# A change to a kernel

A Trainium2 kernel in raw Bass. Each change is traced through the code before it is run; then its result is given, and at the end why.

## The inputs

From the reference program:

~~~python
D_MODEL = 1024
BATCH = 1
SEQ = 512
DEPTH = 2
HGRN_HEADS = 4
HGRN_KEY = 128
HGRN_VAL = 128
HGRN_KW = HGRN_HEADS * HGRN_KEY
HGRN_VW = HGRN_HEADS * HGRN_VAL
HGRN_CHUNK = 64
POOL_WINDOWS = (2, 4, 8, 16)
POOL_GROUP = 128
POOL_WIDTH = POOL_GROUP * len(POOL_WINDOWS)
FOX_HEADS = 16
FOX_HEAD_DIM = 64
FOX_WIDTH = FOX_HEADS * FOX_HEAD_DIM
FOX_BLOCK = 128
EVEN_IN = 2 * HGRN_KW + 2 * HGRN_VW + 2 * POOL_WIDTH
EVEN_MIX = HGRN_VW + POOL_WIDTH
ODD_IN = 4 * FOX_WIDTH + FOX_HEADS
N_EVEN = (DEPTH + 1) // 2
N_ODD = DEPTH // 2
EPS = 1e-6
N_MIXERS = 3
CHUNK = 64
D_FF = 2816
LN_EPS = 1e-5
NORM_EPS = 1e-6
DN_ALPHA = (2 * DEPTH) ** 0.25
DN_BETA = (8 * DEPTH) ** -0.25
GLA_HEADS = 4
GLA_DK = D_MODEL // (2 * GLA_HEADS)
GLA_DV = D_MODEL // GLA_HEADS
GLA_KEY = GLA_HEADS * GLA_DK
GLA_VAL = GLA_HEADS * GLA_DV
GLA_RANK = 16
GLA_TAU = 16.0
GLA_SPLITS = (GLA_KEY, GLA_KEY, GLA_VAL, GLA_VAL, GLA_RANK)
RET_HEADS = 4
RET_DK = D_MODEL // RET_HEADS
ROPE_BASE = 10000.0
def setup_inputs(seed=0):
    out = dict(first_inputs(seed))
    for name, value in second_inputs(seed + 1).items():
        if name != "x":
            out[name + "_2"] = value
    return out
def setup_inputs(seed=0):
    import zlib
    import numpy as np
    out = dict(_drawn_inputs(seed))
    spreads = {}
    factors = {'hgrn_lb': 6.727,
     'hgrn_onorm_g': 6.816,
     'pool_scale': 7.462,
     'fox_qnorm_g': 8.0,
     'fox_knorm_g': 8.0,
     'gla_b_gate_2': 6.227,
     'gla_norm_g_2': 8.0,
     'ret_norm_g_2': 8.0}
    for name, (base, spread) in spreads.items():
        noise = np.random.default_rng([zlib.crc32(name.encode()), seed]).standard_normal(out[name].shape)
        drawn = base * np.exp(spread * noise) if base else spread * noise
        out[name] = __import__('jax').numpy.asarray(drawn.astype(out[name].dtype))
    for name, factor in factors.items():
        out[name] = (out[name] * factor).astype(out[name].dtype)
    return out
~~~

## The kernel

This version passes the check below. Parts that the changes do not touch are left out, as marked.

~~~python
from collections import defaultdict
from contextlib import ExitStack
import numpy as np
import concourse.bass as bass
from concourse import mybir
F32 = mybir.dt.float32
F32R = mybir.dt.float32r
I32 = mybir.dt.int32
ALU = mybir.AluOpType
ACT = mybir.ActivationFunctionType
AX = mybir.AxisListType.X
MULT, ADD, SUB, MAX, MIN = ALU.mult, ALU.add, ALU.subtract, ALU.max, ALU.min
P = 128
T = 512
NT = T // P
D = 1024
KD = D // P
# ... lines 18 to 21 left out
NH = 4
# ... lines 23 to 31 left out
    at, out = 0, {}
# ... lines 33 to 77 left out
    for stage in ("ffn00", "gla", "ffn01", "ffn10", "ret", "ffn11"):
# ... lines 79 to 102 left out
    where, before, last = [], [], {}
    for n, (stage, what, i) in enumerate(PIECES):
# ... lines 105 to 119 left out
    def up(self):
        self.n += 1
        return self.k.sem(self.name), 1
    def at(self):
        return self.k.sem(self.name), self.n
# ... lines 125 to 127 left out
    stage, _, what = name.partition("_")
# ... lines 129 to 139 left out
    def up(self, name, key, step=1):
        self.count[signal(name)] += step
        self.table[name, key] = self.count[signal(name)]
        return self.sem(name), step
    def at(self, name, key):
        assert not self.known or (name, key) in self.known, (name, key)
        return self.sem(name), self.known.get((name, key), 1)
# ... lines 147 to 149 left out
        at, size = COLS[name]
# ... lines 151 to 163 left out
    stage, what, i = PIECES[n]
# ... lines 165 to 180 left out
        at = {"qf": 0, "vg": 1024, "ub": 2048}[what] + i * P
# ... lines 182 to 203 left out
    at = i * 256 + (P if what == "b" else 0)
# ... lines 205 to 214 left out
    k.nc.gpsimd.tensor_tensor(raw, raw, k.gate[:].unsqueeze(1).broadcast_to((P, 2, D)), MULT
                              ).then_inc(*k.up("gated", n))
def scalar_piece(k, n):
    if gated(n):
        k.nc.scalar.wait_ge(*k.at("gated", n))
    else:
        k.nc.scalar.wait_ge(*k.at(f"loaded{buffer(n)}", n))
    if BEFORE[n] is not None:
        k.nc.scalar.wait_ge(*k.at("used", BEFORE[n]))
    k.nc.scalar.activation(k.hi(n), k.w_raw[:, buffer(n), :], ACT.Copy).then_inc(*k.up("w_hi", n))
def vector_piece(k, n):
    k.nc.vector.wait_ge(*k.at("w_hi", n))
    k.nc.vector.tensor_tensor(k.lo(n), k.w_raw[:, buffer(n), :], k.hi(n).bitcast(F32), SUB
                              ).then_inc(*k.up("w_lo", n))
def three(k, out, ws, wl, xs, xl, first, last):
    k.nc.tensor.matmul(out, ws, xs, start=first, stop=False)
    k.nc.tensor.matmul(out, ws, xl, start=False, stop=False)
    return k.nc.tensor.matmul(out, wl, xs, start=False, stop=last)
def project_step(k, n, kk, c, b):
    w = slice(kk * 256 + c * P, kk * 256 + (c + 1) * P)
    return three(k, k.bank[b][:], k.hi(n)[:, w], k.lo(n)[:, w], k.h_hi[:, kk, :], k.h_lo[:, kk, :],
                 kk == 0, kk == KD - 1)
def project_pair(k, n, b0, b1):
    for kk in range(KD):
        project_step(k, n, kk, 0, b0)
        ins = project_step(k, n, kk, 1, b1)
    return ins
def project_one(k, n, c, b):
    for kk in range(KD):
        ins = project_step(k, n, kk, c, b)
    return ins
def half_step(k, n, kk, c, b, half):
# ... lines 247 to 254 stand in the diff
            ins = half_step(k, n, kk, c, b, half)
    return ins
def project_tokens(k, n, o, t, c0=0, width=256):
    x = slice(t * P, (t + 1) * P)
    for kk in range(KD):
        w = slice(kk * 256 + c0, kk * 256 + c0 + width)
        k.nc.tensor.matmul(o, k.h_hi[:, kk, x], k.hi(n)[:, w], start=kk == 0, stop=False)
        k.nc.tensor.matmul(o, k.h_lo[:, kk, x], k.hi(n)[:, w], start=False, stop=False)
        ins = k.nc.tensor.matmul(o, k.h_hi[:, kk, x], k.lo(n)[:, w], start=False, stop=kk == KD - 1)
    return ins
def flip(i, b):
    return b ^ 4 if i == 0 else b
HALF = [slice(0, 256), slice(256, 512)]
OUTS = [(t, c) for t in range(NT) for c in range(2)]
def out_part(k, n, j, c, first, last, hi, lo):
    t, half = OUTS[j]
    x, w, o = slice(t * P, (t + 1) * P), slice(c * D + half * T, c * D + (half + 1) * T), k.bank[4 + j % 4][:]
    k.nc.tensor.matmul(o, hi[:, c, x], k.hi(n)[:, w], start=first, stop=False)
    k.nc.tensor.matmul(o, lo[:, c, x], k.hi(n)[:, w], start=False, stop=False)
    return k.nc.tensor.matmul(o, hi[:, c, x], k.lo(n)[:, w], start=False, stop=last)
def tensor_out(k, n, ready, free, order=(0, 1), hi=None, lo=None):
    pe = k.nc.tensor
    hi, lo = (k.oh_hi, k.oh_lo) if hi is None else (hi, lo)
    pe.wait_ge(*k.at("w_lo", n))
    pe.wait_ge(*k.at(*ready[0]))
    for j in range(4):
        pe.wait_ge(*k.at(*free[j]))
        out_part(k, n, j, order[0], True, False, hi, lo)
    pe.wait_ge(*k.at(*ready[1]))
    for j in range(8):
        if j >= 4:
            pe.wait_ge(*k.at("acc", (n, j - 4)))
            out_part(k, n, j, order[0], True, False, hi, lo)
        ins = out_part(k, n, j, order[1], False, True, hi, lo)
# ... lines 289 to 329 left out
    t, half = OUTS[j]
# ... lines 331 to 333 left out
        ins = k.nc.vector.scalar_tensor_tensor(dst, dst, ALPHA, b, MULT, ADD)
    else:
        ins = k.nc.vector.scalar_tensor_tensor(dst, b, 1.0, dst, MULT, ADD)
# ... lines 337 to 346 left out
def tensor_turn_tile(k, B, t, turn):
    pe, half = k.nc.tensor, t // 2
    pe.wait_ge(*k.at(*turn(t)))
    for j in range(KD):
        if t == 2 and j % 2 == 0:
            pe.wait_ge(*k.at("h_lo", (B, 0, j // 2)))
        at = (j % 2) * 256 + (t % 2) * P
        o, x = k.bank[j // 2][:, at:at + P], k.acc[:, t, j * P:(j + 1) * P]
        if B in MODULATED:
            ins = pe.matmul(o, x, k.diag4[:, t, :], start=True, stop=True)
        else:
            ins = pe.transpose(o, x, k.ident)
        if t % 2 == 1 and j % 2 == 1:
            ins.then_inc(*k.up("turned", (B, half, j // 2)))
# ... lines 361 to 420 left out
        ins = ve.tensor_tensor(k.h_lo[:, j, x], k.val[:, j % 4, x], k.h_hi[:, j, x].bitcast(F32), SUB)
# ... lines 422 to 445 left out
    ve, s, t, half = k.nc.vector, k.stat[:, j // 2, :], j // 2, j % 2
# ... lines 447 to 469 left out
def vector_exit(k, B, n, alpha=False, between=None):
# ... lines 471 to 487 left out
    if between is not None:
        vector_piece(k, between)
    if B != "end":
        vector_features(k, B, 1)
def gpsimd_norm(k, B, before):
    po = k.nc.gpsimd
    l, m = NORM[B]
    if before:
        po.wait_ge(*k.at(*before))
    po.dma_start(k.lng[:], k.a["ln_g_2"][l, m].partition_broadcast(P)).then_inc(*k.up("ln_rows", B, 16))
    po.dma_start(k.lnb[:], k.a["ln_b_2"][l, m].partition_broadcast(P)).then_inc(*k.up("ln_rows", B, 16))
MODULATED = {"even": 0, "odd": 1}
NORM = {"gla": (0, 0), "ffn01": (0, 1), "ffn10": (0, 2), "ret": (1, 0), "ffn11": (1, 1), "end": (1, 2)}
STREAM = {"even": lambda t: ("diag", ("even", t)), "odd": lambda t: ("diag", ("odd", t)),
          "ffn00": lambda t: ("acc", (AT["odd", "out", 3], 2 * t + 1)),
          "gla": lambda t: ("norm", ("gla", t)), "ffn01": lambda t: ("norm", ("ffn01", t)),
          "ffn10": lambda t: ("norm", ("ffn10", t)), "ret": lambda t: ("norm", ("ret", t)),
          "ffn11": lambda t: ("norm", ("ffn11", t))}
LAST = {"odd": AT["even", "out", NH - 1], "ffn00": AT["odd", "out", 3], "gla": AT["ffn00", "o", ROUNDS - 1],
        "ffn01": AT["gla", "out", NH - 1], "ffn10": AT["ffn01", "o", ROUNDS - 1],
        "ret": AT["ffn10", "o", ROUNDS - 1], "ffn11": AT["ret", "ob", NH - 1],
        "end": AT["ffn11", "o", ROUNDS - 1]}
FFN_NEXT = {"ffn00": "gla", "ffn01": "ffn10", "ffn10": "ret", "ffn11": "end"}
HEAD = {S: [n for n, p in enumerate(PIECES) if p[0] == S][0:2]
        for S in ("even", "odd", "ffn00", "gla", "ffn01", "ffn10", "ret", "ffn11")}
def ffn_oh(k, stage, r):
    return (k.oh_hi, k.oh_lo) if r % 2 == 0 else (k.f_oh_hi[stage], k.f_oh_lo[stage])
def ffn_bank(r):
    return 4 if r == 0 else 0
def tensor_ffn(k, stage):
    pe, B = k.nc.tensor, FFN_NEXT[stage]
    n_a, n_b = HEAD[stage]
    pe.wait_ge(*k.at("w_lo", n_a))
# ... lines 521 to 530 stand in the diff
        for s, what in enumerate("ab"):
            n = AT[stage, what, r]
            pe.wait_ge(*k.at("w_lo", n))
            if r > 1:
                pe.wait_ge(*k.at("f_h", (stage, r - 1, s)))
            project_pair(k, n, 2 * s, 2 * s + 1).then_inc(*k.up("used", n))
        if r < ROUNDS - 1:
            hi, lo = ffn_oh(k, stage, r - 1)
            free = evacuated(AT[stage, "o", r - 2]) if r > 1 else [("f_h", (stage, 0, j // 2)) for j in range(4)]
            tensor_out(k, AT[stage, "o", r - 1], [("oh_lo", (stage, r - 1, 0)), ("oh_lo", (stage, r - 1, 1))], free,
                       hi=hi, lo=lo)
    r = ROUNDS - 1
    tensor_exit(k, B, AT[stage, "o", r], [("oh_lo", (stage, r, 0)), ("oh_lo", (stage, r, 1))],
                evacuated(AT[stage, "o", r - 2]), STREAM.get(B), [("f_h", (stage, r, 0)), ("f_h", (stage, r, 1))],
                x=ffn_oh(k, stage, r), n0=AT[stage, "o", r - 1],
                ready0=[("oh_lo", (stage, r - 1, 0)), ("oh_lo", (stage, r - 1, 1))], x0=ffn_oh(k, stage, r - 1))
def ffn_ring(n):
    return ([m for m in range(n + 1, len(PIECES)) if SLOT[m] < SLOTS] + [None] * SLOTS)[SLOTS - 1]
def scalar_ffn(k, stage):
    sc, B = k.nc.scalar, FFN_NEXT[stage]
    sc.preload_act_table(ACT.Silu)
    scalar_piece(k, AT[stage, "a", 1])
    for r in range(ROUNDS):
        for s, what in enumerate("ab"):
            n, c = AT[stage, what, r], ffn_bank(r) + 2 * s
            sc.wait_ge(*k.at("used", n))
            sc.activation(k.f_s[stage][:, s, :], k.bank[c][:], ACT.Silu).then_inc(*k.up("f_silu", (stage, r, s)))
            if r == ROUNDS - 1 and s == 1:
                sc.preload_act_table_set(EXP_LN)
            if s == 0:
                scalar_next(k, n)
            sc.wait_ge(*k.at("f_h", (stage, r, s)))
            if r >= 2:
# ... lines 564 to 573 left out
def vector_next(k, n):
    if ffn_ring(n) is not None:
        vector_piece(k, ffn_ring(n))
# ... lines 577 to 584 left out
def vector_ffn(k, stage):
    ve, B = k.nc.vector, FFN_NEXT[stage]
    vector_piece(k, AT[stage, "a", 1])
    for r in range(ROUNDS):
# ... lines 589 to 600 left out
        if r < ROUNDS - 1:
            vector_piece(k, AT[stage, "o", r])
# ... lines 603 to 635 left out
        at, n = k.vec[name], m.shape[0]
        sp.dma_start(k.vrow[at:at + n, 0, :], m).then_inc(*k.up("vec", 0, 16))
    for name, m in (("qnorm", a["fox_qnorm_g"]), ("knorm", a["fox_knorm_g"])):
        for half in range(2):
            at = k.vec[name]
            sp.dma_start(k.vrow[at:at + 1, 0, half * DH:(half + 1) * DH], m).then_inc(*k.up("vec", 0, 16))
    for m, at in ((a["ln_g_2"], 0), (a["ln_b_2"], 48)):
# ... lines 643 to 673 left out
def gpsimd_first(k, n):
# ... lines 675 to 677 left out
    po.tensor_tensor(w3, w3, k.cond[:].unsqueeze(2).broadcast_to((P, KD, 256)), MULT).then_inc(*k.pool.up())
    for half in (1024, 512):
# ... lines 680 to 684 left out
def vector_first(k, n):
# ... lines 686 to 690 left out
    for kk in range(1, KD):
        ve.wait_ge(*k.dve.at())
        ins = ve.scalar_tensor_tensor(x, w[:, kk * 256:(kk + 1) * 256], k.cond[:, kk:kk + 1], x, MULT, ADD)
        ins.then_inc(*(k.dve.up() if kk < KD - 1 else k.up("first_rows", n)))
def tensor_first(k, n, b):
    pe = k.nc.tensor
    if by_tensor(n):
        pe.wait_ge(*k.at(f"first{n % RING}", n))
        for c in range(2):
            o = k.bank[b][:, 2 * n + c:2 * n + c + 1]
            for kk in range(KD):
                w = slice(kk * 256 + c * P, kk * 256 + (c + 1) * P)
                ins = pe.matmul(o, k.first_w[:, n % RING, w], k.cond[:, kk:kk + 1], start=kk == 0, stop=kk == KD - 1)
# ... lines 704 to 714 left out
def tensor_start(k):
# ... lines 716 to 719 left out
        ins = pe.transpose(k.bank[0][:, g * P:(g + 1) * P], k.vrow[:, g, :], k.ident)
# ... lines 721 to 725 left out
    tensor_turn_tile(k, "even", 0, STREAM["even"])
    tensor_turn_tile(k, "even", 1, STREAM["even"])
# ... lines 728 to 753 left out
        ins = ve.tensor_tensor(k.lbt[:, 4 * r:4 * r + 4], x[r], k.lb[:], SUB)
# ... lines 755 to 768 left out
def vector_start(k):
# ... lines 770 to 791 left out
    vector_piece(k, AT["even", "qf", 0])
    vector_features(k, "even", 0)
    vector_features(k, "even", 1)
    vector_piece(k, AT["even", "vg", 0])
def even_pieces(i):
    late = i == NH - 1
    return (AT["even", "qf", i], AT["even", "vg", i], AT["even", "ub", i],
            AT["even", "out", i - 1] if 0 < i < NH - 1 else None, late)
# ... lines 800 to 810 left out
def sync_even(k):
    for i in range(NH):
        n_qf, n_vg, n_ub, n_out, late = even_pieces(i)
# ... lines 814 to 819 left out
def gpsimd_ada(k, i, j):
# ... lines 821 to 824 left out
    po.tensor_tensor(w3, w3, k.cond[:].unsqueeze(2).broadcast_to((P, KD, P)), MULT).then_inc(*k.pool.up())
    for half in (512, 256):
# ... lines 827 to 832 left out
def gpsimd_even(k):
# ... lines 834 to 837 left out
    for i in range(NH):
        n_qf, n_vg, n_ub, n_out, late = even_pieces(i)
# ... lines 840 to 847 left out
        if late:
# ... lines 849 to 886 left out
def tensor_even_values(k, n, half, bk):
    for t in (2 * half, 2 * half + 1):
        ins = project_tokens(k, n, k.bank[bk[2]][:, t * P:(t + 1) * P], t, 0, P)
    if half == 1:
        ins.then_inc(*k.up("e_v_done", 0))
    for kk in range(KD):
        ins = half_step(k, n, kk, 1, bk[3], half)
    return ins
def tensor_even(k):
    pe, S = k.nc.tensor, "even"
    for i in range(NH):
        n_qf, n_vg, n_ub, n_out, late = even_pieces(i)
        bk = [flip(i, b) for b in range(8)]
        pe.wait_ge(*k.at("w_lo", n_qf))
        if i == 0:
            project_half(k, S, n_qf, 0, (bk[0], bk[1]))
            tensor_turn_tile(k, S, 2, STREAM[S])
            tensor_turn_tile(k, S, 3, STREAM[S])
# ... lines 905 to 907 left out
            project_half(k, S, n_qf, 1, (bk[0], bk[1])).then_inc(*k.up("used", n_qf))
# ... lines 909 to 931 left out
        for m in range(KD):
# ... lines 933 to 947 left out
        pe.wait_ge(*k.at("e_keep", (i, KD - 1)))
# ... lines 949 to 955 left out
        if late:
            n = AT[S, "out", i - 1]
            tensor_out(k, n, [("oh_lo", (S, i - 1, 1)), ("oh_lo", (S, i - 1, 0))],
                       [("e_cross_copied", i)] * 2 + [("e_keep", (i, KD - 2)), ("e_keep", (i, KD - 1))], order=(1, 0))
# ... lines 960 to 965 left out
    tensor_exit(k, "odd", n, [("oh_lo", (S, NH - 1, 1)), ("oh_lo", (S, NH - 1, 0))],
                evacuated(AT[S, "out", NH - 2])[0:3] + [("mod", (1, "gate"))], STREAM["odd"], [("e_rs", NH - 1)],
                order=(1, 0))
def scalar_even(k):
    sc, S = k.nc.scalar, "even"
    sc.wait_ge(*k.at("first_cols", FIRST - 1))
    for i in range(NH):
        n_qf, n_vg, n_ub, n_out, late = even_pieces(i)
        f, lb, oml = k.s_kend[:], k.lb[:, i:i + 1], k.oml[:, i:i + 1]
        bank = [k.bank[flip(i, b)][:] for b in range(8)]
# ... lines 976 to 982 left out
        sc.activation(f, bank[1], ACT.Exp, scale=-1.0).then_inc(*k.act.up())
# ... lines 984 to 1003 left out
        if not late:
# ... lines 1005 to 1016 left out
        if late:
# ... lines 1018 to 1021 left out
        sc.activation(rs, bank[3], ACT.Ln, scale=1.0 / P, bias=k.eps[:, 0:1]).then_inc(*k.act.up())
# ... lines 1023 to 1039 left out
def vector_even(k):
    ve, S = k.nc.vector, "even"
    for i in range(NH):
        n_qf, n_vg, n_ub, n_out, late = even_pieces(i)
        f = k.s_kend[:]
        bank = [k.bank[flip(i, b)][:] for b in range(8)]
        if i:
            vector_piece(k, n_vg)
        if n_out is not None:
            vector_piece(k, n_out)
# ... lines 1050 to 1072 left out
        vector_piece(k, n_ub)
# ... lines 1074 to 1076 left out
        if not late:
            vector_piece(k, AT[S, "qf", i + 1])
        ve.wait_ge(*k.at("e_zero", 0))
        vector_level(k, i, 0)
        for m in range(KD):
# ... lines 1082 to 1101 left out
        if late:
            vector_piece(k, AT[S, "out", i - 1])
            vector_piece(k, AT[S, "out", i])
# ... lines 1105 to 1118 left out
    vector_piece(k, HEAD["odd"][0])
    vector_piece(k, HEAD["odd"][1])
# ... lines 1121 to 1173 left out
def tensor_spread(k, l, banks, free):
    pe = k.nc.tensor
    pe.wait_ge(*k.at("spread", l))
    for c in range(2):
        pe.wait_ge(*k.at(*free[c]))
        pe.matmul(k.bank[banks[c]][:], k.ones, k.val[:, c, :], start=True, stop=True).then_inc(*k.up("spreaded", (l, c)))
def vector_spread(k, l, B):
# ... lines 1181 to 1184 left out
    ve.tensor_tensor(v, k.ident.unsqueeze(1).broadcast_to((P, KD, P)),
                     k.mod[:, l, 16:24].unsqueeze(2).broadcast_to((P, KD, P)), MULT).then_inc(*k.up("spread", l))
def scalar_spread(k, l, banks, B, before=None):
# ... lines 1188 to 1190 left out
    for c in range(2):
        sc.wait_ge(*k.at("spreaded", (l, c)))
        sc.activation(k.gate[:, c * T:(c + 1) * T], k.bank[banks[c]][:], ACT.Copy).then_inc(*k.up("gate", B))
# ... lines 1194 to 1230 left out
        ins = k.nc.tensor.matmul(k.bank[b + e][:, 0:w], k.o_qn[rows, pair, t * P:w], k.o_kn[rows, pair, 0:w],
                                 start=True, stop=True)
    ins.then_inc(*k.up("o_scores", (i, n)))
def tensor_turn(k, i, n):
    t, pair, w = fox_unit(n)
    pe, z = k.nc.tensor, n % 3
    pe.wait_ge(*k.at("o_exp", (i, n)))
    if n:
        pe.wait_ge(*k.at("o_PT", (i, n - 1, 1)))
    else:
        pe.wait_ge(*k.at("o_silu", (i, 1)))
    for e in range(2):
        for j in range(t + 1):
            ins = pe.transpose(k.bank[flip(i, e)][:, j * P:(j + 1) * P], k.o_S[:, z, e, j * P:(j + 1) * P], k.ident)
        ins.then_inc(*k.up("o_turned", (i, n, e)))
def tensor_fox_values(k, i, n):
    t, pair, w = fox_unit(n)
    pe, ob = k.nc.tensor, flip(i, 2 + t % 2)
    if pair == 0:
        pe.wait_ge(*(k.at("o_out", (i, t - 2)) if t >= 2 else k.at("o_norm", (i, "k", 1))))
    pe.wait_ge(*k.at("o_v_copied", (i, 1)))
    for e in range(2):
        pe.wait_ge(*k.at("o_PT", (i, n, e)))
        col = (2 * pair + e) * DH
        for j in range(t + 1):
            ins = pe.matmul(k.bank[ob][:, col:col + DH], k.o_PT[:, e, j * P:(j + 1) * P],
                            k.o_v[:, j, col:col + DH], start=j == 0, stop=j == t)
    ins.then_inc(*k.up("o_values", (i, n)))
def tensor_odd(k):
    pe, S = k.nc.tensor, "odd"
    for i in range(4):
        n_q, n_k, n_v, n_g, n_o = odd_pieces(i)
        bk = [flip(i, b) for b in range(8)]
        pe.wait_ge(*k.at("w_lo", n_q))
        if i == 0:
# ... lines 1266 to 1275 stand in the diff
            tensor_narrow(k, S, 3)
        else:
            pe.wait_ge(*k.at("o_PT", (i - 1, 7, 1)))
            project_pair(k, n_q, 0, 1).then_inc(*k.up("used", n_q))
            pe.wait_ge(*k.at("o_out", (i - 1, 3)))
            pe.wait_ge(*k.at("w_lo", n_k))
            project_pair(k, n_k, 2, 3).then_inc(*k.up("used", n_k))
        for hh in range(4):
            pe.wait_ge(*k.at("o_row", (i, hh)))
            if hh >= 2:
                pe.wait_ge(*k.at("o_bias", (i, hh - 2)))
            elif i:
                pe.wait_ge(*k.at("acc", (n_o - 5, 4 + hh)))
            else:
                pe.wait_ge(*k.at("gate", S))
            pe.matmul(k.bank[bk[4 + hh % 2]][:], k.ones[0:FOX_H, :], k.o_row[:, hh % 2, :], start=True, stop=True
                      ).then_inc(*k.up("o_spread", (i, hh)))
        pe.wait_ge(*k.at("o_bias", (i, 3)))
        tensor_head_norm(k, i, "q", bk[4])
        pe.wait_ge(*k.at("w_lo", n_v))
        for t in range(NT):
            b = 6 + t // 2
            if t % 2 == 0:
                pe.wait_ge(*(k.at("acc", (n_o - 5, b)) if i else k.at("o_fl", 0)))
            ins = project_tokens(k, n_v, k.bank[bk[b]][:, (t % 2) * 256:(t % 2 + 1) * 256], t)
            if t == 1:
                ins.then_inc(*k.up("o_half", n_v))
        ins.then_inc(*k.up("used", n_v))
        for c in range(2):
            pe.wait_ge(*k.at("o_ln", (i, "q", c)))
        tensor_head_norm(k, i, "k", bk[4])
        pe.wait_ge(*k.at("w_lo", n_g))
# ... lines 1308 to 1332 left out
        else:
            tensor_exit(k, "ffn00", n_o, ready, free, STREAM["ffn00"], [("o_PT", (3, 7, 1)), ("o_out", (3, 3))])
def scalar_odd(k):
    sc, S = k.nc.scalar, "odd"
    for i in range(4):
        n_q, n_k, n_v, n_g, n_o = odd_pieces(i)
        bk = [flip(i, b) for b in range(8)]
        if i:
            scalar_piece(k, n_k)
# ... lines 1342 to 1356 left out
        sc.wait_ge(*k.at("used", n_k))
# ... lines 1358 to 1397 left out
def vector_odd(k):
    ve, S = k.nc.vector, "odd"
    for i in range(4):
        n_q, n_k, n_v, n_g, n_o = odd_pieces(i)
        bk = [flip(i, b) for b in range(8)]
        if i:
            vector_piece(k, n_k)
# ... lines 1405 to 1415 left out
        vector_piece(k, n_v)
# ... lines 1417 to 1423 left out
        vector_piece(k, n_g)
        vector_head_norm(k, i, "k", k.o_kn, k.vc("knorm", 0), bk[2])
        vector_piece(k, n_o)
# ... lines 1427 to 1460 left out
        vector_piece(k, n_o + 1)
        if i == 3:
            vector_piece(k, HEAD["ffn00"][1])
# ... lines 1464 to 1483 left out
        ins = k.nc.tensor.matmul(k.bank[b][:, o * P:(o + 1) * P], kend[:, j * P:(j + 1) * P], rhs,
                                 start=True, stop=True)
# ... lines 1486 to 1490 left out
def tensor_diag(k, kk, qq, b):
    for j in range(NT):
        ins = k.nc.tensor.matmul(k.bank[b][:, j * P:(j + 1) * P], kk[:, j * P:(j + 1) * P],
# ... lines 1494 to 1501 left out
        ins = k.nc.tensor.matmul(k.bank[b][:, j * P:T], v[:, j, c * P:(c + 1) * P],
                                 ST[:, j * 640:j * 640 + T - j * P], start=j == 0, stop=j == NT - 1)
# ... lines 1504 to 1521 left out
def tensor_narrow(k, stage, b):
    k.nc.tensor.wait_ge(*k.at("narrow_lo", stage))
    hi, lo = narrow_views(k)
    for kk in range(KD):
        ins = three(k, k.bank[b][:], hi[:, kk, :], lo[:, kk, :], k.h_hi[:, kk, :], k.h_lo[:, kk, :],
                    kk == 0, kk == KD - 1)
    ins.then_inc(*k.up("narrow", stage))
def scalar_log_sigmoid(k, tmp, xb, key):
    sc = k.nc.scalar
    sc.activation(tmp, xb, ACT.Abs).then_inc(*k.act.up())
    sc.wait_ge(*k.act.at())
    sc.activation(tmp, tmp, ACT.Exp, scale=-1.0).then_inc(*k.act.up())
    sc.wait_ge(*k.act.at())
    sc.activation(tmp, tmp, ACT.Ln, bias=k.eps[0:tmp.shape[0], 2:3]).then_inc(*k.up("softplus", key))
def vector_log_sigmoid(k, out, tmp, xb, key):
    k.nc.vector.wait_ge(*k.at("softplus", key))
    k.nc.vector.scalar_tensor_tensor(out, xb, 0.0, tmp, MIN, SUB).then_inc(*k.dve.up())
def gla_pieces(i):
    last = i == NH - 1
    return (AT["gla", "qk", i], AT["gla", "v", i], AT["gla", "r", i],
            AT["gla", "out", i - 1] if 0 < i < NH - 1 else None, last)
def gla_banks(i):
    return 2 if i == NH - 1 else 6
def tensor_gla_values(k, i, tiles):
    n = AT["gla", "v", i]
    for t in tiles:
        o = k.bank[(6 if i == 0 else 4) + t // 2][:, (t % 2) * 256:(t % 2 + 1) * 256]
        ins = project_tokens(k, n, o, t)
        if t == 1:
            ins.then_inc(*k.up("g_v01", i))
        if t == NT - 1:
            ins.then_inc(*k.up("used", n))
def tensor_gla(k):
    pe, S = k.nc.tensor, "gla"
    for i in range(NH):
        n_qk, n_v, n_r, n_out, late = gla_pieces(i)
        b_o = gla_banks(i)
        pe.wait_ge(*k.at("w_lo", n_qk))
        if i == 0:
# ... lines 1561 to 1570 stand in the diff
            pe.wait_ge(*k.at("g_low", 0))
        else:
            pe.wait_ge(*k.at("g_rs_ln", i - 1))
            project_pair(k, n_qk, 0, 1).then_inc(*k.up("used", n_qk))
            pe.wait_ge(*k.at("g_silu", i - 1))
        pe.wait_ge(*k.at("g_wg", i))
        pe.matmul(k.bank[2][:], k.g_wg[:], k.low[:], start=True, stop=True).then_inc(*k.up("g_gate", i))
        if i:
            pe.wait_ge(*k.at("w_lo", n_v))
            pe.wait_ge(*k.at("g_cross_copied", i - 1))
            tensor_gla_values(k, i, range(NT))
        if n_out is not None:
            free = [("g_v_copied", (i, 0)), ("g_v_copied", (i, 1)), ("g_x2", (i - 1, 0)), ("g_x2", (i - 1, 1))]
            tensor_out(k, n_out, [("oh_lo", (S, i - 1, 0)), ("oh_lo", (S, i - 1, 1))], free)
        pe.wait_ge(*k.at("w_lo", n_r))
        pe.wait_ge(*k.at("g_x", i))
        project_pair(k, n_r, 2, 3).then_inc(*k.up("used", n_r))
        pe.wait_ge(*k.at("g_ex", i))
        pe.wait_ge(*k.at("g_v_copied", (i, 1)))
        pe.wait_ge(*k.at("g_k", i))
        if n_out is not None:
            pe.wait_ge(*k.at("acc", (n_out, 5)))
        tensor_cross(k, k.g_q0, k.g_kend, k.g_ex, 4, 5).then_inc(*k.up("g_cross", i))
        if n_out is not None:
            pe.wait_ge(*k.at("acc", (n_out, 7)))
        elif i:
            pe.wait_ge(*k.at("g_x2", (i - 1, 1)))
        tensor_diag(k, k.g_kinv, k.g_qd, 6).then_inc(*k.up("g_diag", (i, 0)))
        tensor_diag(k, k.g_k64, k.g_qd, 7).then_inc(*k.up("g_diag", (i, 1)))
        pe.wait_ge(*k.at("g_cross_copied", i))
        pe.wait_ge(*k.at("g_keep", (i, 1)))
        if late:
            pe.wait_ge(*k.at("g_silu", i))
        for c in range(2):
            tensor_values(k, b_o + c, k.g_v, c, k.g_ST).then_inc(*k.up("g_values", (i, c)))
        pe.wait_ge(*k.at("g_q", i))
        for c in range(2):
            pe.wait_ge(*k.at("g_sq", (i, c)))
            ins = pe.matmul(k.bank[0][:], k.ones, k.g_sq[:, c, :], start=c == 0, stop=c == 1)
        ins.then_inc(*k.up("g_sum", i))
        if late:
            free = [("g_cross_copied", i)] * 2 + [("g_keep", (i, 1))] * 2
            tensor_out(k, AT[S, "out", i - 1], [("oh_lo", (S, i - 1, 0)), ("oh_lo", (S, i - 1, 1))], free)
    n = AT[S, "out", NH - 1]
    tensor_exit(k, "ffn01", n, [("oh_lo", (S, NH - 1, 0)), ("oh_lo", (S, NH - 1, 1))],
                evacuated(AT[S, "out", NH - 2]), STREAM["ffn01"], [("g_rs_ln", NH - 1), ("g_x2", (NH - 1, 1))])
def scalar_gla(k):
    sc, S = k.nc.scalar, "gla"
    s16 = 1.0 / 16.0
    sc.wait_ge(*k.at("g_zero", 0))
    sc.preload_act_table_set(EXP_LN)
    for i in range(NH):
        n_qk, n_v, n_r, n_out, late = gla_pieces(i)
        b_o = gla_banks(i)
        qk, v = (4, 6) if i == 0 else (0, 4)
        if i:
# ... lines 1627 to 1634 stand in the diff
        sc.activation(k.g_x[:], k.bank[2][:], ACT.Identity, bias=k.vc("b_gate", i)).then_inc(*k.up("g_x", i))
        sc.wait_ge(*k.at("g_x", i))
        scalar_log_sigmoid(k, k.g_E[:, 0, :], k.g_x[:], (S, i))
        sc.wait_ge(*k.at("used", n_qk))
        sc.activation(k.g_q[:], k.bank[qk][:], ACT.Copy, scale=P ** -0.5).then_inc(*k.up("g_q", i))
        sc.activation(k.g_k[:], k.bank[qk + 1][:], ACT.Copy).then_inc(*k.up("g_k", i))
        sc.wait_ge(*k.at("g_cum", i))
        sc.activation(k.g_E[:, 0, :], k.g_c64[:], ACT.Exp, scale=s16).then_inc(*k.up("g_E", (i, 0)))
        sc.activation(k.g_E[:, 1, :], k.g_c64[:], ACT.Exp, scale=-s16).then_inc(*k.up("g_E", (i, 1)))
        sc.activation(k.g_E[:, 2, :], k.g_c128[:], ACT.Exp, scale=s16).then_inc(*k.up("g_E", (i, 2)))
        sc.wait_ge(*k.at("g_d", (i, 0)))
        sc.activation(k.g_d[:, 0, :], k.g_d[:, 0, :], ACT.Exp, scale=s16).then_inc(*k.up("g_D", (i, 0)))
        sc.wait_ge(*k.at("g_d", (i, 1)))
        sc.activation(k.g_d[:, 1, :], k.g_d[:, 1, :], ACT.Exp, scale=s16).then_inc(*k.up("g_D", (i, 1)))
        sc.activation(k.g_edge[:], tile_view(k.g_c128[:])[:, :, P - 1], ACT.Exp, scale=s16
                      ).then_inc(*k.up("g_edge", i))
        if i:
            sc.wait_ge(*k.at("g_values", (i - 1, 1)))
        for c in range(2):
# ... lines 1654 to 1660 stand in the diff
            scalar_piece(k, AT[S, "out", i - 1])
        sc.wait_ge(*k.at("g_cross", i))
        scalar_cross(k, k.g_ST[:], 4, 5).then_inc(*k.up("g_cross_copied", i))
        sc.wait_ge(*k.at("used", n_r))
        if i:
            sc.wait_ge(*k.at("g_out", (i - 1, 1)))
        for c in range(2):
            sc.activation(k.g_r[:, c, :], k.bank[2 + c][:], ACT.Silu).then_inc(*k.up("g_silu", i))
        sc.preload_act_table_set(EXP_LN)
        for c in range(2):
            sc.wait_ge(*k.at("g_values", (i, c)))
            sc.activation(k.g_sq[:, c, :], k.bank[b_o + c][:], ACT.Square).then_inc(*k.up("g_sq", (i, c)))
        if late:
            scalar_piece(k, AT[S, "out", i])
        sc.wait_ge(*k.at("g_sum", i))
        sc.activation(k.g_rs[:], k.bank[0][:], ACT.Ln, scale=1.0 / 256, bias=k.eps[:, 0:1]
                      ).then_inc(*k.up("g_rs_ln", i))
        sc.wait_ge(*k.at("g_rs_ln", i))
        sc.activation(k.g_rs[:], k.g_rs[:], ACT.Exp, scale=-0.5).then_inc(*k.up("g_rs", i))
        if i:
            sc.wait_ge(*k.at("used", AT[S, "out", i - 1]))
        for c in range(2):
            sc.wait_ge(*k.at("g_out", (i, c)))
            scalar_split(k, c, k.g_r[:, c, :], (S, i, c))
    scalar_piece(k, HEAD["ffn01"][0])
    scalar_piece(k, HEAD["ffn01"][1])
    scalar_exit(k, "ffn01")
def vector_gla(k):
    ve, S = k.nc.vector, "gla"
    ve.wait_ge(*k.at("used", LAST[S]))
    ve.memset(k.g_ST[:], 0.0).then_inc(*k.up("g_zero", 0))
    for i in range(NH):
        n_qk, n_v, n_r, n_out, late = gla_pieces(i)
        b_o = gla_banks(i)
        if i:
            vector_piece(k, n_v)
        if n_out is not None:
# ... lines 1698 to 1703 stand in the diff
            ve.wait_ge(*k.at("g_edge", i - 1))
        ve.tensor_tensor_scan(k.g_c64[:], k.const("reset64"), k.g_l[:], 0.0, MULT, ADD).then_inc(*k.dve.up())
        ve.tensor_tensor_scan(k.g_c128[:], k.const("reset128"), k.g_l[:], 0.0, MULT, ADD).then_inc(*k.up("g_cum", i))
        ve.wait_ge(*k.at("g_E", (i, 0)))
        ve.wait_ge(*k.at("g_q", i))
        if i:
            ve.wait_ge(*k.at("g_diag", (i - 1, 1)))
        ve.tensor_tensor(k.g_qd[:], k.g_q[:], k.g_E[:, 0, :], MULT)
        ve.wait_ge(*k.at("g_E", (i, 1)))
        ve.wait_ge(*k.at("g_k", i))
        ve.tensor_tensor(k.g_kinv[:], k.g_k[:], k.g_E[:, 1, :], MULT)
        ve.wait_ge(*k.at("g_E", (i, 2)))
        if i:
            ve.wait_ge(*k.at("g_cross", i - 1))
        ve.tensor_tensor(k.g_q0[:], k.g_q[:], k.g_E[:, 2, :], MULT).then_inc(*k.dve.up())
        c8, c4 = tile_view(k.g_c64[:], 64), tile_view(k.g_c128[:])
        ve.wait_ge(*k.at("g_cum", i))
        ve.tensor_tensor(tile_view(k.g_d[:, 0, :], 64), c8[:, :, 63:64].broadcast_to((P, 8, 64)), c8, SUB
                         ).then_inc(*k.up("g_d", (i, 0)))
        ve.tensor_tensor(tile_view(k.g_d[:, 1, :]), c4[:, :, P - 1:P].broadcast_to((P, NT, P)), c4, SUB
                         ).then_inc(*k.up("g_d", (i, 1)))
        ve.wait_ge(*k.at("g_D", (i, 0)))
# ... lines 1726 to 1732 stand in the diff
        vector_piece(k, AT[S, "out", i - 1] if late else AT[S, "qk", i + 1])
        ve.wait_ge(*k.at("g_edge", i))
        ve.wait_ge(*k.dve.at())
        vector_cross(k, k.g_q0, k.g_edge, k.g_ex).then_inc(*k.up("g_ex", i))
        ve.wait_ge(*k.at("g_diag", (i, 0)))
        if i:
            ve.wait_ge(*k.at("g_values", (i - 1, 1)))
        vector_keep(k, k.g_ST[:], k.const("chunk_causal"), 6).then_inc(*k.up("g_keep", (i, 0)))
        ve.wait_ge(*k.at("g_diag", (i, 1)))
        ve.wait_ge(*k.at("g_keep", (i, 0)))
        vector_keep(k, k.g_ST[:], k.const("level", 6 * P, P), 7).then_inc(*k.up("g_keep", (i, 1)))
        if late:
            vector_piece(k, AT[S, "out", i])
            for j in range(8):
                vector_out(k, AT[S, "out", i - 1], j)
        ve.wait_ge(*k.at("g_rs", i))
        for c in range(2):
            ve.scalar_tensor_tensor(k.g_sq[:, c, :], k.bank[b_o + c][:], k.vc("gla_g", c), k.g_rs[:], MULT, MULT
                                    ).then_inc(*k.up("g_x2", (i, c)))
            ve.wait_ge(*k.at("g_x2", (i, c)))
            ve.wait_ge(*k.at("g_silu", i))
            ve.tensor_tensor(k.g_r[:, c, :], k.g_r[:, c, :], k.g_sq[:, c, :], MULT).then_inc(*k.up("g_out", (i, c)))
            vector_split(k, c, k.g_r[:, c, :], (S, i, c))
    vector_piece(k, HEAD["ffn01"][0])
    vector_piece(k, HEAD["ffn01"][1])
    vector_exit(k, "ffn01", AT[S, "out", NH - 1])
def gpsimd_gla(k):
    po, S = k.nc.gpsimd, "gla"
    for i in range(NH):
        po.wait_ge(*(k.at("g_gate", i - 1) if i else k.at("norm", (S, NT - 1))))
        po.dma_start(k.g_wg[:], k.a["gla_w_gate_2"][0][:, i * P:(i + 1) * P]).then_inc(*k.up("g_wg", i, 16))
        if i == 0:
            gpsimd_norm(k, "ffn01", ("norm", (S, NT - 1)))
def ret_pieces(i):
    out = [AT["ret", x, i] for x in ("q", "k", "va", "vb", "ga", "gb")]
# ... lines 1768 to 1779 stand in the diff
        n_q, n_k, n_va, n_vb, n_ga, n_gb, n_oa, n_ob = ret_pieces(i)
        pe.wait_ge(*k.at("w_lo", n_q))
        if i == 0:
# ... lines 1783 to 1792 stand in the diff
            pe.wait_ge(*(k.at("r_norm", (i - 1, 1)) if i > 1 else k.at("r_S", (0, 1))))
            project_pair(k, n_q, 0, 1).then_inc(*k.up("used", n_q))
            tensor_ret_out(k, i - 1)
            pe.wait_ge(*k.at("r_norm", (i - 1, 3)))
            pe.wait_ge(*k.at("w_lo", n_k))
            project_pair(k, n_k, 2, 3).then_inc(*k.up("used", n_k))
        if i:
            tensor_out(k, n_oa, [("oh_lo", (S, i - 1, 0)), ("oh_lo", (S, i - 1, 1))],
                       [("oh_lo", (S, i - 1, c)) for c in range(4)])
            tensor_out(k, n_ob, [("oh_lo", (S, i - 1, 2)), ("oh_lo", (S, i - 1, 3))], evacuated(n_oa),
                       hi=k.o2_hi, lo=k.o2_lo)
        for half, n in enumerate((n_va, n_vb)):
            pe.wait_ge(*k.at("w_lo", n))
            for t in range(NT):
                b = 4 + 2 * half + t // 2
                if i and t % 2 == 0:
                    pe.wait_ge(*k.at("acc", (n_ob, b)))
                ins = project_tokens(k, n, k.bank[flip(i, b)][:, (t % 2) * 256:(t % 2 + 1) * 256], t)
                if t == 1:
                    ins.then_inc(*k.up("r_half", n))
            ins.then_inc(*k.up("used", n))
        for half, n in enumerate((n_ga, n_gb)):
            pe.wait_ge(*k.at("w_lo", n))
            pe.wait_ge(*k.at("r_rot", (i, half)))
            for t in range(NT):
                b = 2 * half + t // 2
                ins = project_tokens(k, n, k.bank[flip(i, b)][:, (t % 2) * 256:(t % 2 + 1) * 256], t)
                if t == 1:
                    ins.then_inc(*k.up("r_half", n))
            ins.then_inc(*k.up("used", n))
        for j in range(NT):
            w = T - j * P
# ... lines 1825 to 1830 left out
        for q in range(NT):
            pe.wait_ge(*k.at("r_S", (i, q)))
# ... lines 1833 to 1841 left out
    tensor_exit(k, "ffn11", n_ob, [("oh_lo", (S, i, 2)), ("oh_lo", (S, i, 3))], [("oh_lo", (S, i, c)) for c in range(4)],
                STREAM["ffn11"], [("r_norm", (i, 3))], x=(k.o2_hi, k.o2_lo), n0=n_oa,
                ready0=[("oh_lo", (S, i, 0)), ("oh_lo", (S, i, 1))], x0=(k.oh_hi, k.oh_lo))
def scalar_ret_out(k, i):
    sc, S = k.nc.scalar, "ret"
    for c in range(4):
        sc.wait_ge(*k.at("r_turned", (i, c)))
# ... lines 1849 to 1855 left out
def scalar_ret(k):
    sc, S = k.nc.scalar, "ret"
# ... lines 1858 to 1863 left out
    for i in range(NH):
        n_q, n_k, n_va, n_vb, n_ga, n_gb, n_oa, n_ob = ret_pieces(i)
        if i:
            scalar_piece(k, n_k)
# ... lines 1868 to 1870 left out
        scalar_piece(k, n_va)
        for half, n in enumerate((n_va, n_vb)):
# ... lines 1873 to 1878 left out
        for half, n in enumerate((n_ga, n_gb)):
            if n + 1 < len(PIECES):
                scalar_piece(k, n + 1)
            for c in range(2):
                sc.wait_ge(*k.at(*(("r_half", n) if c == 0 else ("used", n))))
                if i and half == 0 and c == 0:
                    sc.wait_ge(*k.at("r_turned", (i - 1, 3)))
                sc.activation(k.r_g[:, 2 * c:2 * c + 2, half * 256:half * 256 + 256],
                              k.bank[flip(i, 2 * half + c)][:].rearrange("p (t n) -> p t n", n=256), ACT.Silu
                              ).then_inc(*k.up("r_silu", (i, half, c)))
        sc.preload_act_table_set(EXP_LN)
        for q in range(NT):
            x = k.stat[:, q, 14:15]
            sc.wait_ge(*k.at("r_moments", (i, q)))
            sc.activation(x, k.stat[:, q, 13:14], ACT.Ln, bias=k.eps[:, 0:1]).then_inc(*k.act.up())
            sc.wait_ge(*k.act.at())
            sc.activation(x, x, ACT.Exp, scale=-0.5).then_inc(*k.up("r_rstd", (i, q)))
    scalar_piece(k, AT[S, "ob", NH - 1])
    scalar_ret_out(k, NH - 1)
    scalar_piece(k, HEAD["ffn11"][0])
    for t in range(NT):
        scalar_norm_tile(k, "ffn11", t)
        if t == 1:
            scalar_features(k, "ffn11", 0)
    scalar_piece(k, HEAD["ffn11"][1])
    scalar_features(k, "ffn11", 1)
def vector_rotate(k, i, dst, b, half):
    ve, x1, x2, t = k.nc.vector, k.bank[b][:], k.bank[b + 1][:], k.val
    ve.tensor_tensor(dst[:, 0, :], x1, k.cos[:], MULT)
    ve.tensor_tensor(t[:, 0, :], x2, k.sin, MULT).then_inc(*k.dve.up())
    ve.wait_ge(*k.dve.at())
    ve.tensor_tensor(dst[:, 0, :], dst[:, 0, :], t[:, 0, :], SUB)
    ve.tensor_tensor(dst[:, 1, :], x1, k.sin, MULT)
    ve.tensor_tensor(t[:, 1, :], x2, k.cos[:], MULT).then_inc(*k.dve.up())
    ve.wait_ge(*k.dve.at())
    ve.tensor_tensor(dst[:, 1, :], dst[:, 1, :], t[:, 1, :], ADD).then_inc(*k.up("r_rot", (i, half)))
def vector_ret(k):
    ve, S = k.nc.vector, "ret"
    ve.wait_ge(*k.at("r_tables", 0))
    for i in range(NH):
# ... lines 1919 to 1924 stand in the diff
        vector_rotate(k, i, k.qr, flip(i, 0), 0)
        if i:
            vector_piece(k, n_oa)
            vector_ret_out(k, i - 1)
# ... lines 1929 to 1936 stand in the diff
        for n in (n_va, n_vb, n_ga, n_gb):
            if n + 1 < len(PIECES):
                vector_piece(k, n + 1)
        for j in range(NT):
            w = T - j * P
            ve.wait_ge(*k.at("r_scores", (i, j)))
            if i and j == 0:
                ve.wait_ge(*k.at("r_values", (i - 1, NT - 1)))
            ve.tensor_tensor(k.r_ST[:, j, 0:w], k.bank[flip(i, 4 + j)][:, 0:w], k.dec[:, i, 0:w], MULT
                             ).then_inc(*k.up("r_S", (i, j)))
        for q in range(NT):
            s, x = k.stat[:, q, :], k.val[:, q % 2, :]
            ve.wait_ge(*k.at("r_values", (i, q)))
            ve.bn_stats(s[:, 0:6], k.bank[flip(i, q)][:]).then_inc(*k.dve.up())
            ve.wait_ge(*k.dve.at())
            ve.bn_aggr(s[:, 12:14], s[:, 0:6]).then_inc(*k.up("r_moments", (i, q)))
            ve.wait_ge(*k.at("r_rstd", (i, q)))
            ve.tensor_scalar(x, k.bank[flip(i, q)][:], s[:, 12:13], s[:, 14:15], SUB, MULT).then_inc(*k.up("r_norm", (i, q)))
            ve.wait_ge(*k.at("r_norm", (i, q)))
            ve.tensor_tensor(x, x, k.ng, MULT).then_inc(*k.dve.up())
            ve.wait_ge(*k.dve.at())
            ve.wait_ge(*k.at("r_silu", (i, 1, 1)))
            ve.tensor_tensor(k.r_g[:, q, :], k.r_g[:, q, :], x, MULT).then_inc(*k.up("r_out", (i, q)))
    vector_piece(k, AT[S, "ob", NH - 1])
    vector_ret_out(k, NH - 1)
    vector_piece(k, HEAD["ffn11"][0])
    vector_exit(k, "ffn11", AT[S, "ob", NH - 1], between=HEAD["ffn11"][1])
def gpsimd_ret(k):
    gpsimd_norm(k, "ffn11", ("norm", ("ret", NT - 1)))
def tiles(k):
    sb = k.sb
    k.psum = k.ctx.enter_context(k.nc.psum_tensor("psum", [P, 8, T], F32))
    k.bank = [k.psum[:, b, :] for b in range(8)]
    k.acc = sb("acc", [P, NT, D])
    k.h_hi, k.h_lo = sb("h_hi", [P, KD, T], F32R), sb("h_lo", [P, KD, T], F32R)
# ... lines 1972 to 1977 left out
    k.col8 = sb("col8", [P, 2, KD])
    k.val = sb("val", [P, 4, T])
    k.stat = sb("stat", [P, NT, 24])
    k.narrow_raw = sb("narrow_raw", [P, 2, KD, 16])
# ... lines 1982 to 1989 left out
    k.vec, at = {}, 0
# ... lines 1991 to 1994 left out
    with ExitStack() as c:
        k.gate = sb("gate", [P, D], ctx=c)
        with ExitStack() as c2:
            k.first_w = sb("ada_first", [P, RING, KD * 256], ctx=c2)
# ... lines 1999 to 2023 left out
    for stage in ("ffn00", "ffn01", "ffn10", "ffn11"):
# ... lines 2025 to 2078 left out
~~~

## The check

Each version is built for the chip and then run in the instruction-level simulator with its race detector on. The run must end, and the outputs must be finite and agree with the reference within bounds. A version can fail by a data race, a semaphore race, a deadlock, NaN or inf, wrong values, a read of memory that it has not written, or a refusal by the build. The simulator fills memory that was never written with NaN and refuses most reads of bytes that still belong to an earlier tile. The race detector takes semaphore waits and drains, with what follows from them, as order. Queue order serves between TensorE's matmuls and transposes, except in the row-tile case below; on another engine it does not order a compute instruction's write after an earlier compute instruction's read, whatever the distance. It also counts as data races, when nothing orders them, two engines on one PSUM bank and 32-partition quadrant, reads included; two matmuls from different row tiles of one tiling mode into one bank and quadrant; and two Pool instructions in which different Q7 cores both read or both write the same 16 partitions, the cores being counted from each operand's start partition. A wait on an engine's compute instruction covers its earlier compute instructions. Most reads of SBUF or PSUM bytes last written under another tensor's name are refused, padding included.

## Change 1, to the kernel above

~~~diff
--- before.py
+++ after.py
@@ -247,8 +247,8 @@
     w, x = slice(kk * 256 + c * P, kk * 256 + (c + 1) * P), HALF[half]
     return three(k, k.bank[b][:, x], k.hi(n)[:, w], k.lo(n)[:, w], k.h_hi[:, kk, x], k.h_lo[:, kk, x],
                  kk == 0, kk == KD - 1)
-def project_half(k, S, n, half, banks):
-    for kk in range(KD):
+def project_half(k, S, n, half, banks, steps=range(KD)):
+    for kk in steps:
         if kk % 2 == 0:
             k.nc.tensor.wait_ge(*k.at("h_lo", (S, half, kk // 2)))
         for c, b in enumerate(banks):
@@ -521,10 +521,11 @@
     pe.wait_ge(*k.at("acc", (LAST[stage], 5)))
     project_half(k, stage, n_a, 0, (4, 5))
     tensor_turn_tile(k, stage, 2, STREAM[stage])
-    tensor_turn_tile(k, stage, 3, STREAM[stage])
     pe.wait_ge(*k.at("w_lo", n_b))
     pe.wait_ge(*k.at("acc", (LAST[stage], 7)))
-    project_half(k, stage, n_b, 0, (6, 7))
+    project_half(k, stage, n_b, 0, (6, 7), range(0, KD // 2))
+    tensor_turn_tile(k, stage, 3, STREAM[stage])
+    project_half(k, stage, n_b, 0, (6, 7), range(KD // 2, KD))
     project_half(k, stage, n_a, 1, (4, 5)).then_inc(*k.up("used", n_a))
     project_half(k, stage, n_b, 1, (6, 7)).then_inc(*k.up("used", n_b))
     for r in range(1, ROUNDS):
@@ -1266,10 +1267,11 @@
             pe.wait_ge(*k.at("acc", (LAST[S], 5)))
             project_half(k, S, n_q, 0, (4, 5))
             tensor_turn_tile(k, S, 2, STREAM[S])
-            tensor_turn_tile(k, S, 3, STREAM[S])
             pe.wait_ge(*k.at("w_lo", n_k))
             pe.wait_ge(*k.at("acc", (LAST[S], 7)))
-            project_half(k, S, n_k, 0, (6, 7))
+            project_half(k, S, n_k, 0, (6, 7), range(0, KD // 2))
+            tensor_turn_tile(k, S, 3, STREAM[S])
+            project_half(k, S, n_k, 0, (6, 7), range(KD // 2, KD))
             project_half(k, S, n_q, 1, (4, 5)).then_inc(*k.up("used", n_q))
             project_half(k, S, n_k, 1, (6, 7)).then_inc(*k.up("used", n_k))
             tensor_spread(k, 1, (0, 1), [("h_lo", (S, 1, 3))] * 2)
@@ -1561,10 +1563,11 @@
             pe.wait_ge(*k.at("acc", (LAST[S], 5)))
             project_half(k, S, n_qk, 0, (4, 5))
             tensor_turn_tile(k, S, 2, STREAM[S])
-            tensor_turn_tile(k, S, 3, STREAM[S])
             pe.wait_ge(*k.at("w_lo", n_v))
             pe.wait_ge(*k.at("acc", (LAST[S], 7)))
-            tensor_gla_values(k, 0, (0, 1))
+            tensor_gla_values(k, 0, (0,))
+            tensor_turn_tile(k, S, 3, STREAM[S])
+            tensor_gla_values(k, 0, (1,))
             project_half(k, S, n_qk, 1, (4, 5)).then_inc(*k.up("used", n_qk))
             tensor_narrow(k, S, 3)
             tensor_gla_values(k, 0, (2, 3))
@@ -1627,8 +1630,11 @@
             scalar_piece(k, n_v)
         if n_out is not None:
             scalar_piece(k, n_out)
+        if late:
+            scalar_piece(k, n_r)
         if i == 0:
             scalar_narrow(k, S)
+            scalar_piece(k, n_r)
             sc.wait_ge(*k.at("narrow", S))
             sc.activation(k.low[:], k.bank[3][0:16, :], ACT.Copy).then_inc(*k.up("g_low", 0))
         sc.wait_ge(*k.at("g_gate", i))
@@ -1654,7 +1660,8 @@
             sc.wait_ge(*k.at(*(("g_v01", i) if c == 0 else ("used", n_v))))
             sc.activation(k.g_v[:, 2 * c:2 * c + 2, :].rearrange("p t n -> p (t n)"), k.bank[v + c][:], ACT.Copy
                           ).then_inc(*k.up("g_v_copied", (i, c)))
-        scalar_piece(k, n_r)
+        if 0 < i and not late:
+            scalar_piece(k, n_r)
         if not late:
             scalar_piece(k, AT[S, "qk", i + 1])
         else:
@@ -1698,6 +1705,8 @@
             vector_piece(k, n_out)
         if i == 0:
             vector_narrow(k, S)
+        if i == 0 or late:
+            vector_piece(k, n_r)
         vector_log_sigmoid(k, k.g_l[:], k.g_E[:, 0, :], k.g_x[:], (S, i))
         ve.wait_ge(*k.dve.at())
         if i:
@@ -1726,7 +1735,8 @@
         ve.tensor_tensor(k.g_k64[:], k.g_k[:], k.g_d[:, 0, :], MULT).then_inc(*k.dve.up())
         ve.wait_ge(*k.at("g_D", (i, 1)))
         ve.tensor_tensor(k.g_kend[:], k.g_k[:], k.g_d[:, 1, :], MULT).then_inc(*k.dve.up())
-        vector_piece(k, n_r)
+        if 0 < i and not late:
+            vector_piece(k, n_r)
         if n_out is not None:
             for j in range(8):
                 vector_out(k, n_out, j, i == 1)
@@ -1768,12 +1778,16 @@
     return out + ([AT["ret", "oa", i - 1], AT["ret", "ob", i - 1]] if i else [None, None])
 def tensor_ret_out(k, i):
     pe, S = k.nc.tensor, "ret"
-    pe.wait_ge(*k.at("r_out", (i, NT - 1)))
-    for c in range(4):
-        pe.wait_ge(*k.at("r_S", (i, c)))
-        for q in range(NT):
+    if i == 0:
+        pe.wait_ge(*k.at("r_out", (i, NT - 1)))
+    for q in range(NT):
+        pe.wait_ge(*k.at("r_out", (i, q)))
+        for c in range(4):
+            if q == 0:
+                pe.wait_ge(*k.at("r_S", (i, c)))
             ins = pe.transpose(k.bank[4 + c][:, q * P:(q + 1) * P], k.r_g[:, q, c * P:(c + 1) * P], k.ident)
-        ins.then_inc(*k.up("r_turned", (i, c)))
+            if q == NT - 1:
+                ins.then_inc(*k.up("r_turned", (i, c)))
 def tensor_ret(k):
     pe, S = k.nc.tensor, "ret"
     for i in range(NH):
@@ -1783,10 +1797,11 @@
             pe.wait_ge(*k.at("acc", (LAST[S], 5)))
             project_half(k, S, n_q, 0, (4, 5))
             tensor_turn_tile(k, S, 2, STREAM[S])
-            tensor_turn_tile(k, S, 3, STREAM[S])
             pe.wait_ge(*k.at("w_lo", n_k))
             pe.wait_ge(*k.at("acc", (LAST[S], 7)))
-            project_half(k, S, n_k, 0, (6, 7))
+            project_half(k, S, n_k, 0, (6, 7), range(0, KD // 2))
+            tensor_turn_tile(k, S, 3, STREAM[S])
+            project_half(k, S, n_k, 0, (6, 7), range(KD // 2, KD))
             project_half(k, S, n_q, 1, (4, 5)).then_inc(*k.up("used", n_q))
             project_half(k, S, n_k, 1, (6, 7)).then_inc(*k.up("used", n_k))
         else:
@@ -1919,6 +1934,8 @@
         n_q, n_k, n_va, n_vb, n_ga, n_gb, n_oa, n_ob = ret_pieces(i)
         if i:
             vector_piece(k, n_k)
+        else:
+            vector_piece(k, n_va)
         ve.wait_ge(*k.at("used", n_q))
         if i:
             ve.wait_ge(*k.at("r_scores", (i - 1, NT - 1)))
@@ -1929,8 +1946,8 @@
             vector_piece(k, n_ob)
         ve.wait_ge(*k.at("used", n_k))
         vector_rotate(k, i, k.kr, flip(i, 2), 1)
-        vector_piece(k, n_va)
-        if i:
+        if i:
+            vector_piece(k, n_va)
             for n in (n_oa, n_ob):
                 for j in range(8):
                     vector_out(k, n, j, i == 1 and n == n_oa)
~~~

### Trace

1. Hunks in order.
- `project_half` gains `steps=range(KD)`; KD is 8.
- `tensor_ffn`, `tensor_odd` i=0 and `tensor_ret` i=0: `tensor_turn_tile(..., 3, ...)` (banks 0-3) moves between steps 0-3 and 4-7 of the second head piece's half 0 (banks 6, 7).
- `tensor_gla` i=0: the same tile moves between value tiles 0 and 1 (bank 6).
- `scalar_gla` and `vector_gla`: piece `n_r` moves earlier for i=0 and for the last head. Slots `k.hi`, `k.lo`, `w_raw`; semaphores `w_hi`, `w_lo`.
- `tensor_ret_out`: loops exchanged, waits per `r_out (i, q)`; banks 4-7, `r_g`, `r_turned`.
- `vector_ret`: `vector_piece(k, n_va)` moves ahead of the first rotation for i=0.

2. `project_half` alone. With range(0, 4), kk=0 and kk=2 wait on `h_lo (S, 0, 0)` and `(S, 0, 1)`. With range(4, 8), kk=4 and kk=6 wait on 2 and 3. kk=0 has start and kk=7 has stop, each once. The return value of a split call is unused; both calls carrying `.then_inc(*k.up("used", ...))` run all eight steps. Other callers get the default. Closed.

3. Can the inserted tile spoil the open accumulation in banks 6 and 7? Tile 3 writes `k.bank[j // 2][:, at:at + P]`, j=0..7, so banks 0-3, columns 128-255 or 384-511. The Trainium skill's PSUM page limits the clearing of written bits to the bank holding the output, across the written quadrants. Banks 6 and 7 keep their bits, and step 4 adds to steps 0-3. In banks 6 and 7, half 1 starts only after half 0 has had kk=7, so its clear hits a finished group. Closed by the bank numbers.

4. Does tile 3 overwrite something still read? Tile 2 waits `h_lo (B, 0, j // 2)` at even j, one wait for each of banks 0-3, and still precedes tile 3. Vector and scalar return to those banks after `turned (B, 1, j // 2)`, raised at t=3 with j odd. The order of the four increments is unchanged.

5. Does the later tile 3 make a cycle? It now also follows `w_lo n_b` and `acc (LAST, 7)`. The danger is a vector or scalar queue that prepares n_b only after half-1 features, which need `turned` of half 1. In `vector_exit`, `vector_piece(k, between)` precedes `vector_features(k, B, 1)`. In ret's tail, scalar issues `scalar_piece(k, HEAD["ffn11"][1])` before `scalar_features(k, "ffn11", 1)`. Gla's tail has both head pieces before its exit on both engines; vector does the same at even's end and places `HEAD["ffn00"][1]` in odd's last head. `acc 7` ends the output whose later norm gives tile 3 its input, so it needs nothing from the turn. Some scalar tails and the ffn tails are left out; every printed order is acyclic.

6. Gla's i=0 split. `project_tokens` for t=0 makes eight kk groups in bank 6 columns 0-255 with its own start and stop. Tile 3 follows in banks 0-3, then t=1 in columns 256-511. The clear at t=1 hits only the finished t=0. `g_v01` is raised once, at t=1; `used` once, at t=3 of the later call. Both t=0 and t=1 read tokens 0-255, covered by the `h_lo` half-0 waits in `project_half(k, S, n_qk, 0, ...)`. Closed.

7. Gla pieces, order. Old scalar order at i=0 is r0, qk1; new is r0, qk1. Last head: old is v3, r3, out2, out3; new is v3, r3, out2, out3. Vector has the same orders. For i=1, 2 the condition `0 < i and not late` keeps the old place. Each n_r is issued exactly once. Counts come from `k.up` in issue order, so the tables stay consistent, and a raw-buffer ring that follows piece order sees no inversion.

8. Gla pieces, slot reuse. `scalar_piece` waits `used BEFORE[n]`. `ffn_ring` takes the SLOTS-th following ring piece; `scalar_ffn` prepares a1 explicitly and then the ring successor of a0, consistent with three ring slots. Then r0 follows the last ffn00 output piece, used by the end of ffn00, and r3 follows r2. Scalar already passed `used` of r2 in head 2 before its Silu. With another layout the wait is still explicit. Vector's `lo` write follows `w_hi`, hence that same wait. Can the wait depend on scalar's own later work? At i=0 PE's next requirement from scalar is `g_low`, after n_r; n_r itself asks only for a load and earlier users. No cycle is visible.

9. Do narrow weights share a ring slot with r0? Scalar now writes `k.hi(n_r)` before `sc.wait_ge(*k.at("narrow", S))`, while PE may still read `narrow_views(k)`. The body of `narrow_views` and the allocation lines are left out. Nothing printed places it in a ring slot, so no fault can be asserted.

10. Waits that left with the removed n_r calls. Vector after `g_kend` formerly waited w_hi r; it now meets the qk1 or out2 piece, whose w_hi is later on scalar than `g_v_copied`. `vector_cross` keeps `ve.wait_ge(*k.dve.at())` and `g_edge`. PE still waits `w_lo n_r` before `project_pair(k, n_r, 2, 3)`. Closed.

11. `tensor_ret_out`, i=0. `flip(0, q)` puts values in banks 4-7, which vector reads through `r_norm (0, 3)`. Would an early transpose collide? The kept `r_out (0, NT - 1)` wait covers all those reads before the first write. Closed.

12. `tensor_ret_out`, i=1..3. Values sit in banks 0-3 and scores in 4-7. At q=0 PE waits `r_out (i, 0)`, then for each c `r_S (i, c)` before writing bank 4+c; later q return to banks already released. Vector may still read banks 1-3 for q=1..3, none of them written here. `k.r_g[:, q, ...]` is read only after `r_out (i, q)`; vector's later writes touch other q. Scalar's Silu for the next head waits `r_turned (i - 1, 3)`, now raised at q=3, c=3, the last instruction. The Trainium skill's TensorE page has matmuls complete in program order, so each `r_turned c` covers q=0..2 of its bank. Scalar therefore cannot read banks 4-7 while bank 4+c is still being filled; transposes into a later bank do not touch an earlier one. Vector's r_out chain needs only values and `r_rstd`, issued before, so no cycle. The final call's line is left out; after q=3 it holds the same order as before.

13. `vector_ret`, i=0. n_va now precedes the wait on `used n_q`. It needs w_hi of va. Scalar issues `scalar_piece(k, n_va)` before its value loop; lines just before are left out, but a scalar wait on rotation there is not shown. PE needs only w_lo of q and k for its projection, both done in ret's head. Neither `w_raw` nor `lo` overlaps `k.val`, used by the rotation, and rotation has its own dve waits. For i>0, `vector_piece(k, n_va)` stays first in the joined `if i:`. Order va, vb, ga, gb is kept. Closed.

14. Weighing: no printed line gives a fault. The riskiest printed access is the early transpose into banks 4-7 in heads 1-3, closed by `pe.wait_ge(*k.at("r_S", (i, c)))`, with `r_out (i, q)` covering its source. The residue is the unseen home of the narrow weights, where r0's early write would be a data race, and unseen scalar tails, where a deadlock could lie. The forecast is a pass.

Verdict before the run: it passes the check (chance of passing: 84 in 100).

### Result

The version passed the check. It also gave the right result on a Trainium2 chip.

## Why change 1 passed

A near version failed with a data race:

~~~text
PsumBankConflict: PSUM bank conflict (core 0): PE WRITE(psum) and the earlier DVE READ(psum) both use PSUM bank 5, partitions 0-31, and nothing orders them: the earlier instruction is DVE instruction #1384 and engine PE is only synchronized with DVE instructions through #1381.
[cut]
~~~

From that version to this one:

~~~diff
--- before.py
+++ after.py
@@ -1779,4 +1779,6 @@
 def tensor_ret_out(k, i):
     pe, S = k.nc.tensor, "ret"
+    if i == 0:
+        pe.wait_ge(*k.at("r_out", (i, NT - 1)))
     for q in range(NT):
         pe.wait_ge(*k.at("r_out", (i, q)))
~~~

The risky place is `tensor_ret_out` for head 0. `flip` maps that head's value banks to 4-7, and vector reads them with `bn_stats` and `tensor_scalar` on `k.bank[flip(i, q)][:]`, up to `r_norm (0, 3)`. The transposes write the same banks 4-7. The new loop waits only `r_out (i, 0)` before the transposes of q=0 go into all four banks, and `r_S (0, c)` does not cover vector's later value reads.

The passing code has `if i == 0:` with `pe.wait_ge(*k.at("r_out", (i, NT - 1)))`. That increment follows `r_norm (0, 3)`, which the code waits on before the final multiply, so all four banks are released first.

The near version lacks those two lines. Its message reports a PE write and an unordered DVE read on bank 5, with PE synchronized only through #1381 while the read is #1384. This is likely the q=0, c=1 transpose, after `r_out (0, 0)`, against vector's q=1 read of bank 5. The rule is in the check and the Trainium skill's PSUM page: two engines on one bank and quadrant must be ordered, reads included.

Heads 1-3 keep values in banks 0-3 and scores in 4-7, so there `r_S` is enough.

The trace in hindsight. The forecast was right. Step 11 decided it: the kept `r_out (0, NT - 1)` wait covers the head-0 reads of banks 4-7; step 14 nevertheless ranked heads 1-3 as the riskiest.

Step 12, "needs only values and `r_rstd`": vector also waits `r_silu (i, 1, 1)` before `r_out`. Step 5, "whose later norm gives tile 3 its input": ffn00's tile 3 waits `acc` 7 itself, and odd's waits `diag`. Step 6, "eight kk groups": one group of eight steps. Step 13, "PE needs only `w_lo` of q and k for its projection": PE also waits `acc` and, inside `project_half`, `h_lo`.

Step 8's three-slot layout was a guess. Steps 5, 9, 12 and 13 touched left-out lines. The pass settles the open deadlock and narrow-weight doubts for this version's run.

To carry over. When a loop exchange lets writes start after the first of several per-tile signals, check for each head's bank mapping whether the destination banks still hold tiles that another engine has yet to read.
